# Two transformer layers with token mixers and routed 64-expert feed-forward

A Trainium2 kernel in Tile, and a series of changes to it. Each change is traced through the code, then its result is given.

The kernel runs two layers, each a token mixer followed by a mixture of 64 experts whose columns `Plan` packs into jobs of 128 slots. Inside `moe`, `ranks` and `slots` turn the routing into positions, one-hot masks and token indices; GpSimd gathers token rows by `idx` in layer 0, while layer 1 gathers with one-hot matmuls. For each job TensorE runs gate, up and down products into PSUM banks, using split high and low parts and three matmuls per product where `passes[j]` is 3. Results return to the tokens through `place` and `scatter`, or through accumulating DMAs in `send`. The framework derives waits from the code order of reads and writes, tags such as `k4` and `t8` share a fixed number of slots, and `manual_schedule` keeps the SP and PE queues in code order.

## The inputs

The reference program's inputs, by name, type and shape:

~~~text
x: float32 [1, 256, 1024]
c: float32 [1, 1024]
ctx: float32 [1, 256, 1024]
c_ctx: float32 [1024]
w_mod: float32 [2, 1024, 6144]
b_mod: float32 [2, 6144]
ln1_g: float32 [2, 1024]
ln1_b: float32 [2, 1024]
ln2_g: float32 [2, 1024]
ln2_b: float32 [2, 1024]
ab_w_in: float32 [1, 1024, 1536]
ab_w_fnet: float32 [1, 4, 64, 64]
ab_q_norm: float32 [1, 128]
ab_k_norm: float32 [1, 128]
ab_w_out: float32 [1, 1024, 1024]
na_w_in: float32 [1, 1024, 3072]
na_rpb: float32 [1, 8, 15, 31]
na_w_out: float32 [1, 1024, 1024]
moe_w_router: float32 [2, 1024, 64]
moe_bias: float32 [2, 64]
moe_w_gate: float32 [2, 64, 1024, 256]
moe_w_up: float32 [2, 64, 1024, 256]
moe_w_down: float32 [2, 64, 256, 1024]
sh_w_gate: float32 [2, 1024, 256]
sh_w_up: float32 [2, 1024, 256]
sh_w_down: float32 [2, 256, 1024]
~~~

## The kernel

This version passes the check below. Parts that the changes do not touch are left out, as marked.

~~~python
import math
from contextlib import ExitStack, nullcontext
from itertools import chain
import numpy as np
import concourse.bass as bass
import concourse.tile as tile
from concourse import mybir
from concourse.bass import ds
from concourse._compat import with_exitstack
F32 = mybir.dt.float32
F32R = mybir.dt.float32r
BF = mybir.dt.bfloat16
I32 = mybir.dt.int32
AF = mybir.ActivationFunctionType
OP = mybir.AluOpType
AX = mybir.AxisListType
PSUM = bass.MemoryType.PSUM
DRAM = bass.MemoryType.DRAM
D = 1024
NTOK = 256
HD = 128
NE = 64
NJ = 8
FF = 256
ALPHA = 4.0 ** 0.25
EPS = 1e-6
SCALE = HD ** -0.5
RSCALE = 2.5
FAR = 512.0
MAXB = 96
NK4 = 13
GRP = 2
SG = 8
class Plan:
    def __init__(self, layer):
        self.rank, self.cap, self.jobs = [], [], []
        if layer == 0:
            self.ahead = 3
            by = {}
            d = self.ahead
            for lanes, n in ((5, 2), (4, 6), (3, 22), (2, 29), (1, 2)):
                by[lanes] = list(range(d, d + n))
                d += n
            for e in range(self.ahead):
                self.single(self.col(e, 4))
            for kind in "ptsptpstp5ptsptpstp5ptsptpstp":
                if kind == "5":
                    a, b = self.col(by[5].pop(0), 5), self.col(by[3].pop(0), 3)
                    self.single(a)
                    self.jobs.append([(a, 0, 1, 128), (b, 1, 3, 0)])
                elif kind == "s":
                    self.single(self.col(by[4].pop(0), 4))
                elif kind == "t":
                    a, b, c = self.col(by[3].pop(0), 3), self.col(by[3].pop(0), 3), self.col(by[2].pop(0), 2)
                    self.jobs.append([(a, 0, 3, 0), (b, 3, 1, 0)])
                    self.jobs.append([(b, 0, 2, 32), (c, 2, 2, 0)])
                elif by[1]:
                    self.pack((by[3].pop(0), 3), (by[1].pop(), 1))
                else:
                    self.pair(by[2].pop(0), by[2].pop(0))
        else:
            self.ahead = 4
# ... lines 63 to 65 left out
            big, three = [4, 5], [6, 7, 8]
            for kind in "ptptspt3ptpt3ptptspt3ptptp":
                if kind == "s":
                    self.single(self.col(big.pop(0), 4))
                elif kind == "3":
                    self.pack((three.pop(), 3), (one.pop(), 1))
                elif kind == "t":
                    self.pack((two.pop(0), 2), (one.pop(), 1), (one.pop(), 1))
                else:
                    self.pair(two.pop(0), two.pop(0))
        assert sorted(self.rank) == list(range(NE))
    def col(self, rank, lanes):
        self.rank.append(rank)
        self.cap.append(32 * lanes)
        return len(self.rank) - 1
    def single(self, c):
        self.jobs.append([(c, 0, 4, 0)])
    def pack(self, *rs):
        lane, job = 0, []
        for r, m in rs:
            job.append((self.col(r, m), lane, m, 0))
            lane += m
        self.jobs.append(job)
    def pair(self, r0, r1):
        self.pack((r0, 2), (r1, 2))
PLANS = [Plan(0), Plan(1)]
NJOB = [len(p.jobs) for p in PLANS]
@with_exitstack
def tile_block(ctx: ExitStack, tc: tile.TileContext, I, out):
    nc = tc.nc
    V, A, G, T, S = nc.vector, nc.scalar, nc.gpsimd, nc.tensor, nc.sync
    const = ctx.enter_context(tc.tile_pool(name="const", bufs=1))
    wp = ctx.enter_context(tc.tile_pool(name="wp", bufs=1))
    keep = ctx.enter_context(tc.tile_pool(name="keep", bufs=1))
    pp = ctx.enter_context(tc.tile_pool(name="pp", bufs=8, space=PSUM))
    dp = ctx.enter_context(tc.tile_pool(name="dp", bufs=1, space=DRAM))
    def bank(dt=F32):
        return pp.tile([128, 512], dt, name="bank", tag="bank")
    def w8(shape, name="w8", dt=F32):
        return wp.tile(shape, dt, name=name, tag="w8", bufs=11)
    def halves(name="half", dt=F32):
        return [w8([128, 4, 512], name, dt) for _ in range(2)]
    def row(w, j):
        return w[j // 4][:, j % 4]
    def two(w, j):
        return w[j // 4][:, j % 4:j % 4 + 2]
    def k4(shape, name="k4", dt=F32):
        return keep.tile(shape, dt, name=name, tag="k4", bufs=NK4)
    def k2(shape, name="k2", dt=F32):
        return keep.tile(shape, dt, name=name, tag="k2", bufs=5)
    def t8(shape, name="t8", dt=F32R):
        return keep.tile(shape, dt, name=name, tag="t8", bufs=4)
    def rows(ap_1d, n, name="row"):
        r = k4([128, D], name)
        G.dma_start(r[:n], bass.AP(tensor=ap_1d.tensor, offset=ap_1d.offset, ap=[[0, n], [1, D]]))
        return r
    def split(o_h, o_l, src, eng=V):
        return A.copy(o_h, src), eng.tensor_sub(o_l, src, o_h.bitcast(F32))
    def mm3(p, xh, xl, wh, wl, first, last):
        T.matmul(p, xh, wh, start=first, stop=False)
        T.matmul(p, xl, wh, start=False, stop=False)
        T.matmul(p, xh, wl, start=False, stop=last)
    class Stream:
        def __init__(self, ahead):
            self.items, self.n_load, self.n_work, self.ahead = [], 0, 0, ahead
        def add(self, load, work):
            self.items.append([load, work, None])
        def tick(self, n=1):
            while n > 0:
                if self.n_work == len(self.items):
                    return
                n -= self.items[self.n_work][0] is not None
                while self.n_load < min(self.n_work + self.ahead, len(self.items)):
                    it_ = self.items[self.n_load]
                    it_[2] = it_[0] and it_[0]()
# ... lines 141 to 145 left out
        def drain(self):
            self.tick(len(self.items))
    mwt = I["w_mod"].rearrange("l (j p) n -> l p j n", p=128)
    wm = {}
    def load_wm(k):
        wm[k] = [w8([128, 4, 2, 256]) for _ in range(2)]
        for h in range(2):
            for s in range(2):
                S.dma_start(wm[k][h][:, :, s], mwt[0, :, 4 * h:4 * h + 4, s * 1024 + k * 256:s * 1024 + k * 256 + 256])
    head = const.tile([128, 384], F32, name="head")
# ... lines 156 to 159 left out
    accd = [dp.tile([640, D], F32, name=f"accd{k}") for k in range(2)]
    def load_x(t):
        x = k4([128, D], f"x{t}")
        src = I["x"] if t < 2 else I["ctx"]
        S.dma_start(x, src[0, (t % 2) * 128:(t % 2) * 128 + 128, :])
        return x
    it = const.tile([128, 512], mybir.dt.float16, name="it")
    G.iota(it, pattern=[[1, 512]], base=-int(FAR), channel_multiplier=0, allow_small_or_imprecise_dtypes=True)
    ib = const.tile([128, 160], BF, name="ib")
    G.iota(ib, pattern=[[1, 160]], base=1, channel_multiplier=0, allow_small_or_imprecise_dtypes=True)
    pid = const.tile([128, 1], F32, name="pid")
# ... lines 171 to 173 left out
    ub = const.tile([128, 128], BF, name="ub")
    V.tensor_scalar(ub, dif, 0.0, None, op0=OP.is_gt)
    uinc = const.tile([64, 64], F32, name="uinc")
    V.tensor_scalar(uinc, dif[:64, :64], 0.0, None, op0=OP.is_ge)
    onesb = const.tile([128, 128], BF, name="onesb")
    V.memset(onesb, 1.0)
    onesf = const.tile([128, 128], F32, name="onesf")
    V.memset(onesf, 1.0)
    epst = const.tile([128, 1], F32, name="epst")
    V.memset(epst, EPS)
    warm = const.tile([128, 1], F32, name="warm")
    A.activation(warm, epst, AF.Silu)
    rkc, rko, capr, jmask = [], [], [], []
    for l, pl in enumerate(PLANS):
        r = const.tile([64, 2], F32, name=f"rkc{l}")
# ... lines 189 to 192 left out
    scT = const.tile([128, NJ, 32], F32, name="scT")
# ... lines 194 to 197 left out
    rowsd = dp.tile([2, 80, 128], F32, name="rowsd")
    MODROW = {"g1": 0, "B2": 16, "A2": 32, "g2": 48, "lg": 64, "lb": 72}
    acol, bcol = {}, {}
    raw = []
    lnc = const.tile([128, 2, NJ], F32, name="lnc")
    par = []
    for l in range(2):
        raw.append(const.tile([128, 7, 2, NJ], F32, name=f"raw{l}"))
        par.append(const.tile([128, 8 + 2 * l, NJ], F32, name=f"par{l}"))
# ... lines 207 to 210 left out
    def mod_mm(p, w, js):
        for j in js:
            g = j % 4
            T.matmul(p[32 * g:32 * g + 32], scT[:, j, :], w[:, j - js[0], :], start=j < 4, stop=j >= 4,
                     tile_position=(0, 32 * g))
    pend_mod = []
    def mod_flush():
        fs = pend_mod[:]
        pend_mod.clear()
        for f in fs:
            f()
    def group_rows(m):
        q = bank()
        for k in range(4):
            T.transpose(q[:, k * 128:k * 128 + 128], m[:, k * 128:k * 128 + 128], ident)
        return q.rearrange("p (k g s) -> p s k g", k=4, g=4)[:, 0:2]
    def mod_columns(l, s, p, wait=False):
        def copy():
            m = k2([128, 512], "mods")
            A.copy(m, p)
            pend_mod.append(lambda: V.reduce_sum(raw[l][:, s // 2, :, (s % 2) * 4:(s % 2) * 4 + 4], group_rows(m), axis=AX.X))
# ... lines 232 to 235 left out
    def mod_affine(l, hs=slice(0, NJ)):
        if l not in acol:
            acol[l] = const.tile([128, 2, NJ], F32, name=f"acol{l}")
            bcol[l] = const.tile([128, 2, NJ], F32, name=f"bcol{l}")
# ... lines 240 to 244 left out
        if l:
            tb = const.tile([128, 2, NJ], F32, name=f"tb{l}")
# ... lines 247 to 273 left out
            def load():
                w = alloc([128, 4, 512])
                S.dma_start(w, mwt[l, :, 4 * h:4 * h + 4, s * 512:s * 512 + 512])
                return w
# ... lines 278 to 285 left out
        def last(w):
            mod_flush()
            done(l)
# ... lines 289 to 294 left out
    def modrow(l, nm, s):
        o = MODROW[nm] + (8 * s if nm in ("g1", "B2", "A2", "g2") else 0)
        return rows(rowsd[l, o:o + 8].rearrange("j p -> (j p)"), 128)
    def spread(col):
        r = k4([128, D], "spread")
        for n in range(2):
            p = bank()
            for k in range(4):
                T.transpose(p[:, k * 128:k * 128 + 128], col[:, 4 * n + k:4 * n + k + 1].to_broadcast([128, 128]), ident)
            A.copy(r[:, n * 512:n * 512 + 512], p)
        return r
# ... lines 306 to 308 left out
        def turn(j):
            ps[j] = bank()
            for t in range(4):
                T.transpose(ps[j][:, t * 128:t * 128 + 128], xt[t][:, j * 128:j * 128 + 128], ident)
# ... lines 313 to 320 left out
    def make_hT1():
        hh, hl = [[t8([128, 4, 512], "hT") for _ in range(2)] for _ in range(2)]
        def turn(s, jj):
            p = bank()
            for k in range(2):
# ... lines 326 to 345 left out
    class Stats:
        def __init__(self, pool, n, bufs=1):
            self.mv = pool.tile([128, n, 2], F32, name="mv", tag=f"mv{n}", bufs=bufs)
            self.rs = pool.tile([128, 3, n], F32, name="rs", tag=f"rs{n}", bufs=bufs)
            self.pool, self.n = pool, n
        def of(self, xs, root=False):
            for t, x in enumerate(xs):
                st = self.pool.tile([128, 2, 6], F32, name="st", tag="st", bufs=2)
# ... lines 354 to 367 left out
        def __getitem__(self, t):
            return self.mv[:, t, 0:1], self.rs[:, 0, t:t + 1]
    def softmax(p, nk, mixp, scale, bias=None):
# ... lines 371 to 373 left out
        mx = mixp.tile([128, 4], F32, name="mx", tag="mx", bufs=6)
# ... lines 375 to 387 left out
    def behind():
        return tc.issue_after(order["PT"].ins) if "PT" in order else nullcontext()
    def w_parts(shape, src, eng=V):
        wh, wl = k4(shape, "wh", F32R), k4(shape, "wl", F32R)
        order["parts"] = split(wh, wl, src, eng)
        return wh, wl
    ready_parts = {}
    def prefetch(w, jj, eng=V):
        if (id(w), jj) not in ready_parts:
            ready_parts[id(w), jj] = w_parts([128, 2, 512], two(w, jj), eng)
# ... lines 398 to 414 left out
    def token_major(h):
        def f(p, i, j, wh, wl):
            sl = slice(i * 128, i * 128 + 128)
            mm3(p, h(0, j, sl), h(1, j, sl), wh, wl, j == 0, j == NJ - 1)
        return f
    def channel_major(h, n):
        def f(p, i, j, wh, wl):
            c = slice(i * 128, i * 128 + 128)
            xh, xl = h(0, j, slice(0, n)), h(1, j, slice(0, n))
            mm3(p[:, :n], wh[:, c], wl[:, c], xh, xl, j == 0, j == NJ - 1)
        return f
    def w_out_load(mp, wo, n, q):
        w = mp.tile([128, 2, 512], F32, name="wos", tag="wos", bufs=3)
        S.dma_start(w, wo.rearrange("(j p) n -> p j n", p=128)[:, 2 * q:2 * q + 2, n * 512:n * 512 + 512])
        return w
    def w_out_split(store, n, q, w):
        if q == 0:
            store[n] = [halves("wo", F32R) for _ in range(2)]
        hi, lo = [two(o, 2 * q) for o in store[n]]
        split(hi, lo, w, G)
    def mixer_ab(mp, st):
        W = I["ab_w_in"][0].rearrange("(j p) n -> p j n", p=128)
        ws = {}
        def load_w(n, k):
            if k == 0:
                ws[n] = halves()
            S.dma_start(two(ws[n], 2 * k), W[:, 2 * k:2 * k + 2, n * 512:n * 512 + 512])
# ... lines 442 to 466 left out
        gn = mp.tile([128, 2, 128], F32, name="gn")
# ... lines 468 to 486 left out
        def heads(x, s, q, h0):
# ... lines 488 to 490 left out
            rr = mp.tile([128, 3, 4], F32, name="rr", tag="rr", bufs=6)
# ... lines 492 to 550 left out
        def fourier_b(gp):
            p = bank()
            for k in range(2):
                T.matmul(p, bd[:, k, gp, :], ab[gp][:, k].rearrange("p s n -> p (s n)"), start=k == 0, stop=k == 1)
            split(yh[0][:, gp], yl[0][:, gp], p)
# ... lines 556 to 562 left out
        def attend(h, s, t, ps):
# ... lines 564 to 566 left out
            PT = PTs[0]
# ... lines 568 to 596 left out
            def step(fs_):
                st.tick(1)
                for f in fs_:
                    f()
            return [lambda fs_=fs_: step(fs_) for fs_ in fs]
        def run_all(fs):
            for f in fs:
                f()
# ... lines 605 to 621 left out
        def loads(n):
            return [[lambda k=k: load_w(n, k)] for k in range(4)]
        def pre(fs, k, out):
            return lambda: out.append(fs[k]())
        def run(out, k):
            return lambda: out[k]()
# ... lines 628 to 661 left out
        def out_load(k):
            wl_[k] = w_out_load(mp, I["ab_w_out"][0], k // 4, k % 4)
        def out_split(k):
            w_out_split(wo, k // 4, k % 4, wl_.pop(k))
            if k + 3 < 8:
                out_load(k + 3)
# ... lines 668 to 675 left out
    def preload_na():
        W = I["na_w_in"][0].rearrange("(j p) n -> p j n", p=128)
        def load(c):
            w = halves()
            for h in range(2):
                S.dma_start(w[h], W[:, 4 * h:4 * h + 4, c * 512:c * 512 + 512])
            return w
# ... lines 683 to 689 left out
    def mods_na():
        m = na.pop("mod")
        for s in range(2):
            mod_slice(1, 4 + s, m[s])
        mod_flush()
    def mixer_na(mp):
# ... lines 696 to 698 left out
        mod_stream(st, 1, range(6, 12), mod_rows,
                   lambda shape: mp.tile(shape, F32, name="mh", tag="mh", bufs=2))
# ... lines 701 to 733 left out
        def score(n, hh, t):
            p = bank()
            T.matmul(p, qT[n][:, hh, t * 128:t * 128 + 128], kv[n][0][:, hh], start=True, stop=True)
            return softmax(p, 512, pools[-1], 1.0, bt[t][:, n * 4 + hh])
        def attend(n, hh, t, ps):
            PT = k4([128, 4, 128], "PT")
# ... lines 740 to 759 left out
        for jj in range(2):
            last = turn(0, jj)
        prefetch(na[0], 0)
        with tc.issue_after(last[0].ins), tc.issue_after(last[1].ins):
# ... lines 764 to 770 left out
        def turns(*a):
            for s, jj in a:
                turn(s, jj)
        tail = lambda: next(g, None)
        with tc.issue_after(last[0].ins), tc.issue_after(last[1].ins):
# ... lines 776 to 779 left out
        def both_():
            st.tick()
            tail()
# ... lines 783 to 797 left out
        def part(t, n, j):
            if j == 0:
                pos_[t][n] = bank()
            T.matmul(pos_[t][n], yT[j // 4][:, j % 4, t * 128:t * 128 + 128], row(wo[n], j), start=j == 0,
                     stop=j == NJ - 1)
# ... lines 803 to 808 left out
        def out_of(t, mp, mid):
# ... lines 810 to 825 left out
            if t:
                for c_ in (kv, qT, bt, yT, wo):
                    c_.clear()
            return pos_.pop(t)
        return out_of
    def norm_h2(l, t, ps, rw_, mp):
# ... lines 832 to 862 left out
    h2d = dp.tile([512, D], F32, name="h2d")
    xd = dp.tile([512, D], F32, name="xd")
    def moe(l, out_of, nt, mp, pre=lambda: None, post=lambda: None):
        n2 = nt * 128
        pl = PLANS[l]
        NS = pl.ahead
# ... lines 869 to 879 left out
        def load_dn(d_ap, tile=w8):
            w = tile([128, 2, D])
            S.dma_start(w, d_ap.rearrange("o (p j) n -> p (o j) n", j=2))
            return w
        def expert_dn(c, e):
# ... lines 885 to 887 left out
            wd = [k4([128, D], "dn"), mp.tile([128, D], F32, name="dnx")]
# ... lines 889 to 892 left out
        def experts(cs):
# ... lines 894 to 900 left out
            for c, e in zip(new, es):
                have[c][1] = early.pop(c, None) or expert_dn(c, e)
        cst = mp.tile([128, 2, NE], F32, name="cst")
        S.dma_start(cst, I[f"cols{l}"])
        jm = mp.tile([128, NJOB[l], 3], F32, name="jm")
# ... lines 906 to 908 left out
        rb = mp.tile([128, NE], F32, name="rb")
# ... lines 910 to 916 left out
        M = mp.tile([128, nt, NE], BF, name="M")
        wT = k2([64, 4, 128], "wT")
        h2T = []
        def route(t, hp):
# ... lines 921 to 929 left out
            sg = mp.tile([128, NE], F32, name="sg", tag="sg", bufs=2)
            A.activation(sg, p[:, :NE], AF.Sigmoid)
            se = mp.tile([128, NE], F32, name="se", tag="se")
            V.tensor_add(se, sg, rb)
            t8_ = mp.tile([128, 8], F32, name="t8_", tag="t8_", bufs=2)
            V.max(out=t8_, in_=se)
            mr = mp.tile([128, NE], F32, name="mr", tag="mr")
            V.match_replace(out=mr, in_to_replace=t8_, in_values=se, imm_value=-1e30)
            V.tensor_tensor(M[:, t], mr, se, op=OP.not_equal)
            ss = mp.tile([128, 2], F32, name="ss", tag="ss", bufs=2)
            V.scalar_tensor_tensor(sg, sg, 1.0, M[:, t], op0=OP.mult, op1=OP.mult, accum_out=ss[:, 0:1])
            V.reciprocal(ss[:, 1:2], ss[:, 0:1])
            V.tensor_scalar(sg, sg, ss[:, 1:2], RSCALE, op0=OP.mult, op1=OP.mult)
            V.tensor_copy(ws0[:, t], sg[:, :NS])
            sgs[t] = sg
            yield
        def route_T(t):
            p = bank()
            T.transpose(p[:NE, :128], sgs.pop(t), ident)
            A.copy(wT[:, t], p[:NE, :128])
        sgs = {}
        rk = mp.tile([64, 8], F32, name="rk")
        ordi = mp.tile([1, 64], I32, name="ordi")
        wt = mp.tile([128, nt, NE + 2, 5], BF, name="wt")
        pos = mp.tile([128, nt, NE], F32, name="pos")
        ws0 = mp.tile([128, nt, NS], F32, name="ws0")
# ... lines 956 to 968 left out
        def weight_parts(w, lo, hi):
            for k in range(3):
                V.tensor_copy(wt[:, :, lo:hi, k], w)
                if k < 2:
                    V.tensor_sub(w, w, wt[:, :, lo:hi, k])
        def ranks():
            running(pos, M, 0, NS)
            p = bank()
            for t in range(nt):
                T.matmul(p[:NE, 0:1], M[:, t], onesb[:, 0:1], start=t == 0, stop=t == nt - 1)
            V.scalar_tensor_tensor(rk[:, 0:1], p[:NE, 0:1], rkc[l][:, 0:1], rkc[l][:, 1:2], op0=OP.mult, op1=OP.add)
            route_T(nt - 1)
            weight_parts(ws0, 0, NS)
            yield
            p = bank()
            T.transpose(p[:NE, :NE], rk[:, 0:1].to_broadcast([64, 64]), ident[:64, :64])
            perm = mp.tile([64, 64], F32, name="perm")
# ... lines 986 to 1000 left out
            yield
            running(pos, M, NS, NE)
            weight_parts(wr[:, :, NS:], NS, NE)
            yield
        jobs = pl.jobs
        njob = len(jobs)
        wsl = mp.tile([128, njob], F32, name="wsl")
        tok = mp.tile([128, njob], F32, name="tok")
        idx = mp.tile([128, njob], I32, name="idx")
        sent = range(3, njob - 4, 2) if l == 0 else ()
        idx2 = mp.tile([96, njob], I32, name="idx2")
        def token_index(i_, t_, e_):
            V.tensor_scalar(e_, t_, 0.0, pid[:t_.shape[0]], op0=OP.is_equal, op1=OP.mult)
            V.scalar_tensor_tensor(i_, t_, FAR, e_, op0=OP.add, op1=OP.add)
        def slot_info(sl, w_, t_, i_):
            V.reduce_sum(w_, sl[:, :, 0:3], axis=AX.X)
            V.tensor_add(t_, sl[:, :, 3], sl[:, :, 4])
            if l:
                V.tensor_scalar(i_, t_, FAR, None, op0=OP.add)
            else:
                token_index(i_, t_, sl[:, :, 0])
        n0 = max(j for j in range(njob) if jobs[j][0][0] < NS) + 1
        group = [0, n0, n0 + 4] + list(range(n0 + 4 + SG, njob, SG)) + [njob]
        def all_slots():
            for j0, j1 in zip(group, group[1:]):
                yield from slots(j0, j1)
                ready[0] = j1
                yield
        def slots(j0, j1):
            n = j1 - j0
            p = bank()
            ohs = {}
            def marks(j):
                ohs[j] = []
                for t in range(nt):
                    oh = mp.tile([128, 128], BF, name="oh", tag="oh", bufs=2 * nt)
                    for c, lane, m, off in jobs[j]:
                        V.tensor_scalar(oh[:, 32 * lane:32 * (lane + m)], ib[:, off:off + 32 * m], pos[:, t, c:c + 1],
                                        None, op0=OP.is_equal)
                    ohs[j].append(oh)
            def second(j):
                c, lane, m, off = jobs[j][1]
                for t, oh in enumerate(ohs[j]):
                    T.matmul(p[:32 * m, 256 + 2 * (j - j0):258 + 2 * (j - j0)], oh[:, 32 * lane:32 * (lane + m)],
                             wt[:, t, c, 3:5], start=t == 0, stop=t == nt - 1)
            def second_index(j):
                m = jobs[j][1][2]
                tk = mp.tile([96, 2], F32, name="tk2", tag="tk2", bufs=2)[:32 * m]
                V.tensor_copy(tk, p[:32 * m, 256 + 2 * (j - j0):258 + 2 * (j - j0)])
# ... lines 1050 to 1052 left out
            for j in range(j0, j1):
                if j + 1 < j1:
                    marks(j + 1)
                yield
                c0 = min(sg_[0] for sg_ in jobs[j])
                if j in sent and len(jobs[j]) > 1:
                    second(j)
                for t, oh in enumerate(ohs.pop(j)):
                    T.matmul(p[:, (j - j0) * 15:(j - j0) * 15 + 15], oh, wt[:, t, c0:c0 + 3, :],
                             start=t == 0, stop=t == nt - 1)
            sm = mp.tile([128, SG, 5, 3], F32, name="sm", tag="sm", bufs=1)
            sl = mp.tile([128, SG, 5], F32, name="sl", tag="sl", bufs=1)
            V.tensor_mul(sm[:, :n], p[:, :n * 15].rearrange("p (j c k) -> p j k c", c=3, k=5),
                         jm[:, j0:j1, None, :].to_broadcast([128, n, 5, 3]))
            V.reduce_sum(sl[:, :n], sm[:, :n], axis=AX.X)
            slot_info(sl[:, :n], wsl[:, j0:j1], tok[:, j0:j1], idx[:, j0:j1])
            for j in range(j0, j1):
                if j in sent and len(jobs[j]) > 1:
                    second_index(j)
        def act(p, w):
            a = mp.tile([128, FF], F32, name="a", tag="k1", bufs=4)
            s = mp.tile([128, FF], F32, name="s", tag="k1", bufs=4)
# ... lines 1075 to 1077 left out
        def act_sigmoid(p):
            a = mp.tile([128, FF], F32, name="a", tag="k1", bufs=4)
            s = mp.tile([128, FF], F32, name="s", tag="k1", bufs=4)
# ... lines 1081 to 1084 left out
        def act_T(a, passes):
# ... lines 1086 to 1089 left out
            if passes == 4:
                aT = mp.tile([128, 2, 128], F32, name="aT", tag="k1", bufs=4)
                A.copy(aT, src)
                return aT
            hl = [mp.tile([128, 2, 128], F32R, name="aT" + n, tag="k1", bufs=4) for n in "hl"]
            split(hl[0], hl[1], src)
            return hl
        def act_mul(p, w, passes):
            return act_T(act(p, w), passes)
# ... lines 1099 to 1128 left out
                        d = ws[k][1]
                        d = d[j] if isinstance(d, list) else d[:, j]
                        T.matmul(p[sl], aT[:, j, sl], d[:, n * 512:n * 512 + 512], start=j == 0, stop=j == 1, **kw)
                ps.append(p)
            return ps
        def gu_parts(w, jj):
            shape = [128, 2, 2, FF]
            if jj == 4:
                p = t8([128, 2] + shape[1:], "parts")
                wh, wl = p[:, 0], p[:, 1]
            else:
                wh, wl = k4(shape, "wh", F32R), k4(shape, "wl", F32R)
            split(wh, wl, w[0][jj // 4][:, :, jj % 4:jj % 4 + 2], V)
            return wh, wl
        def gate_up3(x, w):
            p = bank()
            for jj in range(0, NJ, 2):
                wh, wl = gu_parts(w, jj)
                for j in range(2):
                    J = jj + j
                    mm3(p, x[0](J, slice(0, 128)), x[1](J, slice(0, 128)), wh[:, :, j, :], wl[:, :, j, :], J == 0, J == NJ - 1)
            return p
        def down3(aT, w):
            ps = [bank(), bank()]
            for j in range(2):
                wh, wl = w_parts([128, D], w[1][:, j, :], V)
                for n in range(2):
                    r = slice(n * 512, n * 512 + 512)
                    mm3(ps[n], aT[0][:, j, :], aT[1][:, j, :], wh[:, r], wl[:, r], j == 0, j == 1)
            return ps
        def shared_expert(t):
            p = bank()
            for q in range(2):
                for j in range(NJ):
                    T.matmul(p[:, q * FF:q * FF + FF], h2T[t][:, j], shared[0][q][:, j], start=j == 0, stop=j == NJ - 1)
                if q == 0:
                    yield
            a = act_sigmoid(p)
# ... lines 1167 to 1173 left out
        if l == 0:
            xgs = [k4([128, D], f"xg{i}") for i in range(2)]
            for x in xgs:
                V.memset(x, 0.0)
        def both(xs, j0, xT):
            for k in range(2):
                xs[j0 + k] = lambda j, sl, k=k: xT[j // 4][:, j % 4, k * 128 + sl.start:k * 128 + sl.stop]
        after = []
        x_stats = Stats(mp, 2)
        def stats():
            x_stats.of(xt[0:2], True)
# ... lines 1185 to 1202 left out
        def add_g2(t, r, p):
            V.tensor_add(xt[t][:, r], xt[t][:, r], p)
        def gather(x, idx_col):
            G.indirect_dma_start(out=x, out_offset=None, in_=h2d[:n2, :],
                                 in_offset=bass.IndirectOffsetOnAxis(ap=idx_col, axis=0),
                                 bounds_check=n2 - 1, oob_is_err=False)
        def slots_T(x, passes):
            if passes == 3:
                xT = [k4([128, NJ, 128], "xT", F32R) for _ in range(2)]
            else:
                xT = k4([128, NJ, 128], "xT")
            parts = [lambda j, sl, x=x: x[:, j, sl] for x in (xT if passes == 3 else [xT])]
            yield parts if passes == 3 else parts[0]
            for q in range(2):
                p = bank()
                for j in range(4):
                    T.transpose(p[:, j * 128:j * 128 + 128], x[:, (q * 4 + j) * 128:(q * 4 + j) * 128 + 128], ident)
                src = p.rearrange("p (j s) -> p j s", j=4)
                if passes == 3:
                    split(xT[0][:, q * 4:q * 4 + 4], xT[1][:, q * 4:q * 4 + 4], src)
                else:
                    A.copy(xT[:, q * 4:q * 4 + 4], src)
                yield
        def gather_mm(j0):
            two = range(j0, min(j0 + 2, njob))
            oh = k2([128, nt, 2, 128], "ohr", F32R)
            for t in range(nt):
                for j in two:
                    for c, lane, m, off in jobs[j]:
                        V.tensor_scalar(oh[:, t, j - j0, 32 * lane:32 * (lane + m)], ib[:, off:off + 32 * m],
                                        pos[:, t, c:c + 1], None, op0=OP.is_equal)
# ... lines 1234 to 1248 left out
        def tokens(t_col):
            ss = k2([128, 512], "ss", F32R)
            V.tensor_scalar(ss[:, :n2], it[:, :n2], t_col, None, op0=OP.is_equal)
            return ss
        def place(ps, t_col, times=None, ss=None):
            yy = t8([128, 2, D], "yy")
            for n in range(2):
                r = slice(n * 512, n * 512 + 512)
                y = ps[n]
                if times is not None:
                    y = k2([128, 512], "tmp")
                    V.tensor_mul(y, ps[n], times[:, r])
                split(yy[:, 0, r], yy[:, 1, r], y)
            return yy, ss if ss is not None else tokens(t_col)
        def send(j, ps):
            y = t8([128, D], "yd", F32)
            A.copy(y[:, :512], ps[0])
            V.tensor_copy(y[:, 512:], ps[1])
            for k, (c, lane, m, off) in enumerate(jobs[j]):
                i_ = (idx2 if k else idx)[:32 * m, j:j + 1]
                G.indirect_dma_start(out=accd[k][:, :], out_offset=bass.IndirectOffsetOnAxis(ap=i_, axis=0),
                                     in_=y[32 * lane:32 * (lane + m)], in_offset=None, compute_op=OP.add)
        def fetch(t):
            for a in accd:
                y = k4([128, D], "ad")
                S.dma_start(y, a[t * 128:t * 128 + 128, :])
                V.tensor_add(acc[t], acc[t], y)
# ... lines 1276 to 1286 left out
        opos = mp.tile([128, nt, NE], F32, name="opos")
        nbk = mp.tile([1, 1], I32, name="nbk")
        blk = mp.tile([1, 2, MAXB], I32, name="blk")
        nbase = mp.tile([128, MAXB], F32, name="nbase")
        def overflow():
            OV = M
            V.tensor_tensor(OV, pos, cst[:, None, 1].to_broadcast([128, nt, NE]), op=OP.is_gt)
            running(opos, OV)
            yield
            p = bank()
            for t in range(nt):
                T.matmul(p[:NE, 0:1], OV[:, t], onesb[:, 0:1], start=t == 0, stop=t == nt - 1)
            tm = mp.tile([64, 4], F32, name="tm")
            for k in range(4):
                V.tensor_scalar(tm[:, k:k + 1], p[:NE, 0:1], k * 128.0, None, op0=OP.is_gt)
            V.reduce_sum(rk[:, 3:4], tm, axis=AX.X)
            yield
            p = bank()
            T.matmul(p[:NE, 0:1], uinc, rk[:, 3:4], start=True, stop=True)
            T.matmul(p[:, 1:2], onesf[:NE, :], rk[:, 3:4], start=True, stop=True)
            V.tensor_scalar(rk[:, 4:5], p[:NE, 0:1], -FAR, None, op0=OP.add)
            V.tensor_sub(rk[:, 5:6], rk[:, 4:5], rk[:, 3:4])
            V.tensor_copy(nbk, p[0:1, 1:2])
            ind = k2([64, 2, MAXB], "ind")
            for k in range(2):
                V.tensor_scalar(ind[:, k], it[:64, :MAXB], rk[:, 4 + k:5 + k], None, op0=OP.is_ge)
            V.tensor_sub(ind[:, 1], ind[:, 1], ind[:, 0])
            yield
            p = bank()
            T.matmul(p[:, 0:MAXB], rk[:, 2:3].to_broadcast([64, 128]), ind[:, 1], start=True, stop=True)
            T.matmul(p[:, 128:128 + MAXB], rk[:, 3:4].to_broadcast([64, 128]), ind[:, 0], start=True, stop=True)
            T.matmul(p[:, 256:256 + MAXB], pid[:64].to_broadcast([64, 128]), ind[:, 1], start=True, stop=True)
            V.tensor_copy(blk[:, 0], p[0:1, 0:MAXB])
            V.tensor_copy(blk[:, 1], p[0:1, 256:256 + MAXB])
            V.tensor_scalar(nbase, it[:, :MAXB], FAR, None, op0=OP.add)
            V.tensor_sub(nbase, nbase, p[:, 128:128 + MAXB])
            V.tensor_scalar(nbase, nbase, 128.0, None, op0=OP.mult)
            yield
        def root_table():
            with tc.issue_after(order["act"].ins):
                A.activation(warm, epst, AF.Sqrt)
        def last_job(j, sc, g2, add_x):
            segs = jobs[j]
            es = [ds(S.value_load(ordi[0:1, sg_[0]:sg_[0] + 1], min_val=0, max_val=NE - 1), 1) for sg_ in segs]
            wgu = [[], []]
# ... lines 1332 to 1335 left out
            for n in range(2):
                r = slice(n * 512, n * 512 + 512)
                for e, w in zip(es, wd):
                    S.dma_start(w[:, :, r], I["moe_w_down"][l, e].rearrange("o (p j) n -> p (o j) n", j=2)[:, :, r])
            xT = xs.pop(j)
            ss = tokens(tok[:, j:j + 1])
            def two_pieces():
                next(sc)
                next(sc)
# ... lines 1345 to 1354 left out
        def overflow_blocks():
            n_blk = nc.values_load(nbk[0:1, 0:1], min_val=0, max_val=MAXB)
            with tc.For_i(0, n_blk) as i:
                ecol = mp.tile([1, 2], I32, name="ecol", tag="ecol")
# ... lines 1359 to 1362 left out
                pc = mp.tile([128, nt], F32, name="pc", tag="pc")
                V.tensor_scalar(pc, opos[:, :, r].rearrange("p t o -> p (t o)"), nbase[:, ds(i, 1)], None,
                                op0=OP.subtract)
                wc = mp.tile([128, nt, 5], BF, name="wc", tag="wc")
                V.tensor_copy(wc, wt[:, :, r, :].rearrange("p t o k -> p t (o k)"))
                p = bank()
                for t in range(nt):
                    oh = mp.tile([128, 128], BF, name="oh", tag="oh", bufs=2 * nt)
                    V.tensor_scalar(oh, ib[:, :128], pc[:, t:t + 1], None, op0=OP.is_equal)
                    T.matmul(p[:, :5], oh, wc[:, t, :], start=t == 0, stop=t == nt - 1)
                w1 = mp.tile([128, 1], F32, name="w1", tag="w1")
                t1 = mp.tile([128, 1], F32, name="tk1", tag="tk1")
                i1 = mp.tile([128, 1], I32, name="i1", tag="i1")
                sl1 = mp.tile([128, 1, 5], F32, name="sl1", tag="sl1")
# ... lines 1377 to 1379 left out
                V.memset(x1, 0.0)
                gather(x1, i1)
                tr = slots_T(x1, 4)
                xT = next(tr)
                for _ in tr:
                    pass
                p = gate_up(xT, [w], [0])
                for _ in scatter([place(down(act_mul(p, w1, 4), [w], [0]), t1)]):
                    pass
                stats()
        passes = []
        for sg_ in jobs:
            passes.append(3 if l == 0 and len(sg_) == 1 and len(passes) > 2 else 4)
        grp, sc = [], iter(())
        over = overflow()
        LA = 3 if l == 0 else 2
        with tc.manual_schedule(engines={mybir.EngineType.SP, mybir.EngineType.PE}):
            hps, h2p, have = {}, {}, {}
            def static(c):
                have[c] = [load_gu(slice(c, c + 1)), load_dn(I["moe_w_down"][l, c:c + 1], lambda shape: t8(shape, "dn", F32))]
            if l:
                static(0)
            rw_ = {}
            lgb = [modrow(l, nm, 0) for nm in ("lg", "lb")]
            routes, pre_p = {}, {}
            def route_step(t):
                if t not in routes:
                    routes[t] = route(t, hps.pop(t))
                next(routes[t])
            lag = 2 if l == 0 else 1
            if l == 0:
                xt.append(load_x(0))
            for t in range(nt):
# ... lines 1413 to 1415 left out
                if t == nt - 1:
                    for c in range(1, NS) if l else range(1):
                        static(c)
                hps[t], affine = norm_h2(l, t, ps, rw_, mp)
# ... lines 1420 to 1423 left out
            if l == 0:
                for c in range(1, NS):
                    static(c)
            shs = [shared_expert(t) for t in range(nt)]
            def sh_step(*ts):
                for t in ts:
                    next(shs[t], None)
# ... lines 1431 to 1433 left out
            def slots_until(j):
                while ready[0] < min(j, njob):
                    next(more)
            xs = {}
            if l == 0:
# ... lines 1439 to 1451 left out
                sh_step(1, 2)
                slots_until(n0)
                affine()
                for j in range(2):
                    gather(xgs[j], idx[:, j:j + 1])
                next(rank)
                sh_step(3, 3)
                next(rank)
                sh_step(2)
                tr = slots_T(xgs[0], passes[0])
                xs[0] = next(tr)
                for _ in tr:
# ... lines 1464 to 1466 left out
            else:
# ... lines 1468 to 1474 left out
                sh_step(1)
                slots_until(n0)
                gm = gather_mm(0)
                affine()
# ... lines 1479 to 1483 left out
                next(rank)
                for c in range(NS, NS + 2):
                    early[c] = expert_dn(c, ds(S.value_load(ordi[0:1, c:c + 1], min_val=0, max_val=NE - 1), 1))
            for j in range(njob - l):
                segs = jobs[j]
                n_grp = 1 if sent and 2 < j < njob - 4 else GRP
                n_piece = -(-2 * nt // GRP)
                experts([sg_[0] for sg_ in segs])
                if j == njob - 1:
                    g2s = [modrow(l, "g2", s) for s in range(nt // 2)]
                    for t in range(nt):
                        xt[t] = k4([128, D], f"xr{t}")
                        S.dma_start(xt[t], xd[t * 128:t * 128 + 128, :])
                ws = [have[sg_[0]] for sg_ in segs]
                if l and j % 2 == 0 and 0 < j < njob - 2:
                    gm = gather_mm(j + 2)
                    both(xs, j + 2, next(gm))
                xT = xs.pop(j)
                if l and j == njob - 2:
                    next(gm, None)
                    g2s = [spread(raw[l][:, 5, 0])]
                if j == njob - 1:
                    for _ in sc:
                        pass
                    pre()
                p = pre_p.pop(j, None) or (gate_up3(xT, ws[0]) if passes[j] == 3 else gate_up(xT, ws, segs))
                if l and j == 0:
                    pre_p[1] = gate_up(xs[1], [have[sg_[0]] for sg_ in jobs[1]], jobs[1])
                a = act(p, wsl[:, j:j + 1])
                if j == njob - 1:
                    root_table()
                    add[0] = fold(g2s)
                if l:
                    if j == 0:
                        next(rank)
                        sh_step(1)
                        slots_until(3)
                        gm = gather_mm(2)
                        both(xs, 2, next(gm))
                        for _ in gm:
                            pass
                        experts((NS, NS + 1))
                        pre_p[2] = gate_up(xs[2], [have[sg_[0]] for sg_ in jobs[2]], jobs[2])
                        sh_step(1, 1)
                    next(gm, None)
                else:
                    if j + 2 < njob:
                        gather(xgs[j % 2], idx[:, j + 2:j + 3])
                    if j + 1 < njob:
                        tr = slots_T(xgs[(j + 1) % 2], passes[j + 1])
                        xs[j + 1] = next(tr)
                        next(tr)
                for _ in range(n_piece // 2):
                    next(sc, None)
                aT = act_T(a, passes[j])
                if l == 0:
                    next(tr, None)
                if l == 0 and j == 0:
                    sh_step(3)
                for _ in range(n_piece - n_piece // 2):
                    next(sc, None)
                ps = down3(aT, ws[0]) if passes[j] == 3 else down(aT, ws, segs)
                if j == 0:
                    for _ in rank:
                        pass
                next(more, None)
                next(more, None)
                slots_until(j + 1 + LA)
                if j >= n0 + 2:
                    next(over, None)
                if l and j == njob - 2:
                    for _ in sc:
                        pass
                    add_x = add[0] = fold(g2s)
                if j in sent:
                    send(j, ps)
                else:
                    grp.append(place(ps, tok[:, j:j + 1]))
                if sent and 0 <= j - (njob - 5) < nt:
                    fetch(j - (njob - 5))
                if len(grp) >= n_grp or j >= njob - 2:
                    for _ in sc:
                        pass
                    sc, grp = scatter(grp), []
            if l:
                last_job(njob - 1, sc, g2s[0], add_x)
                stats()
            else:
# ... lines 1572 to 1580 left out
    def fold_ctx():
        for t in (2, 3):
            V.tensor_mul(acc[t], acc[t], g2c[0])
            V.tensor_add(xt[t], xt[t], acc[t])
        g2c.clear()
    def normalize(st, xs):
        for t, x in enumerate(xs):
            mu, rs = st[t]
            V.tensor_scalar(x, x, mu, rs, op0=OP.subtract, op1=OP.mult)
# ... lines 1590 to 1597 left out
    def finish1(st, lg, lb):
# ... lines 1599 to 1603 left out
        nm = const.tile([128, 1], F32, name="nm1")
# ... lines 1605 to 1617 left out
    mp = mix0.enter_context(tc.tile_pool(name="mix0", bufs=1))
# ... lines 1619 to 1632 left out
    with tc.tile_pool(name="moe0", bufs=1) as mp:
        normalize(moe(0, out0, 4, mp, preload_na, mods_na)[0], xt[:2])
    with tc.tile_pool(name="mix1", bufs=1) as mp:
        with tc.manual_schedule(engines={mybir.EngineType.SP, mybir.EngineType.PE}):
            out1 = mixer_na(mp)
    with tc.tile_pool(name="moe1", bufs=1) as mp:
        st, lgb = moe(1, out1, 2, mp)
        finish1(st, *lgb)
def _shape_constants():
    c = {}
    for l, pl in enumerate(PLANS):
# ... lines 1644 to 1646 left out
        c[f"cols{l}"] = cols
        m = np.zeros((128, len(pl.jobs), 3), np.float32)
        for j, segs in enumerate(pl.jobs):
            c0 = min(s[0] for s in segs)
            for col, lane, n, _ in segs:
                m[32 * lane:32 * (lane + n), j, col - c0] = 1.0
        c[f"jmask{l}"] = m
    half, nf = HD // 2, HD // 4
# ... lines 1655 to 1691 left out
_INS = ["x", "ctx", "w_mod", "ln2_g", "ln2_b", "ab_w_in", "ab_w_fnet",
        "ab_q_norm", "ab_k_norm", "ab_w_out", "na_w_in", "na_w_out", "moe_w_router", "moe_bias", "moe_w_gate",
        "moe_w_up", "moe_w_down", "sh_w_gate", "sh_w_up", "sh_w_down"]
def kernel(**inputs):
# ... lines 1696 to 1703 left out
    for n, a in host.items():
        arrays[f"in_{n}_dram"] = a
        I[n] = nc.dram_tensor(f"in_{n}_dram", a.shape, mybir.dt.from_np(a.dtype), kind="ExternalInput").ap()
    out = nc.dram_tensor("out_0_dram", (1, NTOK, D), F32, kind="ExternalOutput").ap()
# ... lines 1708 to 1712 left out
~~~

## The check

Each version is built for the chip and then run in the instruction-level simulator with its race detector on. The run must end, and the outputs must be finite and agree with the reference within bounds. A version can fail by a data race (a PSUM bank conflict among them), a semaphore race, a deadlock, NaN or inf, wrong values, a read of memory that it has not written, or a refusal by the build. The simulator fills memory that was never written with NaN and refuses most reads of bytes that still belong to an earlier tile. Tile gives a tile its slot at its first write; tiles of one tag take their slots in the order in which the code first writes them, while other ready work may be reordered; a deadlock over slots is found when the kernel is built.

## Change 1, to the kernel above

~~~diff
--- before.py
+++ after.py
@@ -1138,7 +1138,7 @@
                 wh, wl = p[:, 0], p[:, 1]
             else:
                 wh, wl = k4(shape, "wh", F32R), k4(shape, "wl", F32R)
-            split(wh, wl, w[0][jj // 4][:, :, jj % 4:jj % 4 + 2], V)
+            split(wh, wl, w[0][jj // 4][:, :, jj % 4:jj % 4 + 2], G if jj in (2, 6) else V)
             return wh, wl
         def gate_up3(x, w):
             p = bank()
~~~

In `gu_parts`, the subtraction that makes `wl` moves from the Vector engine to GpSimd for `jj` 2 and 6, while the other passes stay on Vector. Two things are to be checked: whether every operand of the moved `tensor_sub` lies in memory that GpSimd can reach, and whether the GpSimd queue, shared with `gather` and `send`, keeps an order in which the `k4` slots come free.

For `jj` 2 and 6 the test `jj == 4` is false, so `wh` and `wl` come from `k4`, a tag of the pool `keep`, which names no `space` and therefore lies in SBUF. The source slice ends at index 4 of its third dimension, so its tile holds at least 2 x 4 x 256 fp32 values, 8 KiB per partition, while a `bank()` tile has 2 KiB. The Trainium skill's PSUM page bars GpSimd from PSUM, and all three operands of the subtraction are in SBUF.

In code order, a three-pass job `j` puts two subtractions on GpSimd, then `gather` for job `j + 2`, then `send` if `j in sent`. A subtraction waits for its weight load, for `A.copy` and for a `k4` slot. A `wh`/`wl` pair comes free after the six matmuls of its pass, and `manual_schedule` keeps PE in code order. `gather` waits for transposes of `xgs[j % 2]` issued before this iteration, and `send` waits for copies of an earlier `down3` or `down`. The move leaves the code order of first writes and last reads of `k4` tiles as it is in the passing kernel, and the other waits point to earlier code, so the queue closes no circle. The third matmul of `mm3` reads `wl` after its write.

Verdict: it passes the check.

Result: the version passed the check.

## Change 2, to the kernel above

This one passes the check and is taken as given; later changes start from it.

~~~diff
--- before.py
+++ after.py
@@ -38,12 +38,14 @@
             self.ahead = 3
             by = {}
             d = self.ahead
-            for lanes, n in ((5, 2), (4, 6), (3, 22), (2, 29), (1, 2)):
+            for lanes, n in ((5, 2), (4, 6), (3, 22), (2, 28), (1, 3)):
                 by[lanes] = list(range(d, d + n))
                 d += n
             for e in range(self.ahead):
-                self.single(self.col(e, 4))
-            for kind in "ptsptpstp5ptsptpstp5ptsptpstp":
+                self.col(e, 3)
+            a = self.col(by[3].pop(0), 3)
+            self.jobs += [[(0, 0, 3, 0), (1, 3, 1, 0)], [(1, 0, 2, 32), (2, 2, 2, 0)], [(2, 0, 1, 64), (a, 1, 3, 0)]]
+            for kind in "ptsptpstp5ptsptpstp5ptsptpspp":
                 if kind == "5":
                     a, b = self.col(by[5].pop(0), 5), self.col(by[3].pop(0), 3)
                     self.single(a)
@@ -1019,7 +1021,7 @@
                 V.tensor_scalar(i_, t_, FAR, None, op0=OP.add)
             else:
                 token_index(i_, t_, sl[:, :, 0])
-        n0 = max(j for j in range(njob) if jobs[j][0][0] < NS) + 1
+        n0 = min(j for j in range(njob) if jobs[j][-1][0] >= NS)
         group = [0, n0, n0 + 4] + list(range(n0 + 4 + SG, njob, SG)) + [njob]
         def all_slots():
             for j0, j1 in zip(group, group[1:]):
@@ -1527,7 +1529,7 @@
                         sh_step(1, 1)
                     next(gm, None)
                 else:
-                    if j + 2 < njob:
+                    if 0 < j < njob - 2:
                         gather(xgs[j % 2], idx[:, j + 2:j + 3])
                     if j + 1 < njob:
                         tr = slots_T(xgs[(j + 1) % 2], passes[j + 1])
@@ -1549,6 +1551,8 @@
                 next(more, None)
                 next(more, None)
                 slots_until(j + 1 + LA)
+                if l == j == 0:
+                    gather(xgs[0], idx[:, 2:3])
                 if j >= n0 + 2:
                     next(over, None)
                 if l and j == njob - 2:
~~~

## Change 3, on top of change 2

~~~diff
--- before.py
+++ after.py
@@ -1140,7 +1140,7 @@
                 wh, wl = p[:, 0], p[:, 1]
             else:
                 wh, wl = k4(shape, "wh", F32R), k4(shape, "wl", F32R)
-            split(wh, wl, w[0][jj // 4][:, :, jj % 4:jj % 4 + 2], V)
+            split(wh, wl, w[0][jj // 4][:, :, jj % 4:jj % 4 + 2], G if jj in (2, 6) else V)
             return wh, wl
         def gate_up3(x, w):
             p = bank()
@@ -1153,7 +1153,7 @@
         def down3(aT, w):
             ps = [bank(), bank()]
             for j in range(2):
-                wh, wl = w_parts([128, D], w[1][:, j, :], V)
+                wh, wl = w_parts([128, D], w[1][:, j, :], G if j else V)
                 for n in range(2):
                     r = slice(n * 512, n * 512 + 512)
                     mm3(ps[n], aT[0][:, j, :], aT[1][:, j, :], wh[:, r], wl[:, r], j == 0, j == 1)
~~~

The low-part subtractions for `jj` 2 and 6 in `gu_parts` and for the second half in `down3` move from Vector to GpSimd. Two things are to be checked: whether GpSimd's order of these subtractions, `gather` and `send` lets every `k4` slot be released for its next tile, and whether each `mm3` waits for the `wl` that GpSimd writes from SBUF operands.

In a three-pass job, GpSimd receives the subtractions of `jj` 2 and 6, then `gather` for job `j + 2`, then the subtraction of `down3`'s second half, then `send` where `j in sent`. Each subtraction waits for a weight load, its own `A.copy` and a `k4` slot. The slots go out in code order, and the live ranges end in code that does not depend on who subtracts: a `gu_parts` pair after six matmuls, a `down3` pair after its two `mm3`, both on PE in code order under `manual_schedule`. `gather` needs transposes issued before this iteration, and `send` needs the copies of `ps`. No entry waits for one behind it, so slots keep coming free.

`wh` and `wl` lie in `keep`, an SBUF pool. `w[1][:, j, :]` is a half of a [128, 2, D] tile, 8 KiB per partition and thus larger than a `bank()` tile, and the `w[0]` slice comes from a tile of at least 8 KiB. GpSimd can read all of them. `split` writes `wl` before `mm3` reads it in its third matmul, so the framework makes that matmul wait for GpSimd's completion, and the subtraction for `A.copy`.

Verdict: it passes the check.

Result: the version passed the check.

## Change 4, on top of change 2

~~~diff
--- before.py
+++ after.py
@@ -1529,7 +1529,7 @@
                         sh_step(1, 1)
                     next(gm, None)
                 else:
-                    if 0 < j < njob - 2:
+                    if j + 2 < njob:
                         gather(xgs[j % 2], idx[:, j + 2:j + 3])
                     if j + 1 < njob:
                         tr = slots_T(xgs[(j + 1) % 2], passes[j + 1])
@@ -1551,8 +1551,6 @@
                 next(more, None)
                 next(more, None)
                 slots_until(j + 1 + LA)
-                if l == j == 0:
-                    gather(xgs[0], idx[:, 2:3])
                 if j >= n0 + 2:
                     next(over, None)
                 if l and j == njob - 2:
~~~

Job 2's gather moves from after `slots_until(j + 1 + LA)` in the first iteration to the common place ahead of `slots_T`, under `j + 2 < njob`. Two things are to be checked: whether `slot_info` has written `idx[:, 2:3]` by the time the gather at `j` 0 is issued, and whether job 0's transposes have read `xgs[0]` before that gather overwrites it.

`n0` is 2, because job 2 holds column 3 and `NS` is 3, so `group` begins 0, 2, 6. Ahead of the loop, `slots_until(n0)` stops once `ready[0]` is 2. The first group's `slot_info` has then written `idx[:, 0:2]`, which the two gathers before the loop read. Column 2 belongs to `slots(2, 6)`. In the iteration `j` 0, the first steps of `more` are the two `next(more, None)` after `down`, and `slots_until(j + 1 + LA)`, that is `slots_until(4)`, completes the group after them. The condition `j + 2 < njob` is true at `j` 0, so `gather(xgs[0], idx[:, 2:3])` is issued right after `act`, ahead of all of these.

The other place holds: `slots_T(xgs[0], passes[0])` is drained before the loop, so job 0's transposes stand before the gather and it waits for them.

The index read does not hold. The framework orders a read only after writes that stand earlier in the code; here the only write of column 2 stands later. The gather therefore takes its row indices from bytes of `idx` that this tile has never written.

Verdict: it reads memory that it has not written, or goes out of bounds.

Result: the version read memory that it had not written, or went out of bounds.

~~~text
RuntimeError: Attempt to read data for sbuf tensor idx_1825 (id: 259) accessed memory that's potentially conflicting with
  - wos_1421 (line 429, id: 190)
~~~
